# A change to a kernel

A Trainium2 kernel in Tile. Each change is traced through the code before it is run; then its result is given, and at the end why.

## The inputs

From the reference program:

~~~python
D_MODEL = 2048
BATCH = 1
SEQ = 256
DEPTH = 1
CHUNK = 64
Q_BLOCK = 128
MIX_WIDTH = D_MODEL
DIFF_HEADS = 4
DIFF_QK_DIM = 128
DIFF_V_DIM = 2 * DIFF_QK_DIM
DIFF_WIDTH = DIFF_HEADS * DIFF_V_DIM
GMLP_CHUNK = 128
GMLP_GROUPS = 8
GMLP_GROUP_DIM = 128
GMLP_WIDTH = GMLP_GROUPS * GMLP_GROUP_DIM
IN_DIM = 3 * DIFF_HEADS * 2 * DIFF_QK_DIM // 2 * 2 // 2 * 1 + 0
IN_DIM = 2 * (DIFF_HEADS * 2 * DIFF_QK_DIM) + DIFF_WIDTH + 2 * GMLP_WIDTH
NUM_BUCKETS = 32
MAX_DISTANCE = 128
FFN_HIDDEN = ((8 * D_MODEL // 3 + 255) // 256) * 256
PLE_DIM = 256
EPS = 1e-6
NEG_INF = -1e30
N_META = 16
POOL_WIDTH = D_MODEL
POOL_WINDOWS = (2, 4, 8, 16)
N_POOL_GROUPS = len(POOL_WINDOWS)
POOL_GROUP = POOL_WIDTH // N_POOL_GROUPS
CONV_WIDTH = D_MODEL
CONV_K = 3
N_BRANCHES = 2
FFN_HIDDEN_2 = ((8 * D_MODEL // 3 + 255) // 256) * 256
IN_PROJ_WIDTH = POOL_WIDTH + 3 * CONV_WIDTH + N_BRANCHES * D_MODEL
_drawn_inputs = setup_inputs
def setup_inputs(seed=0):
    out = dict(first_inputs(seed))
    for name, value in second_inputs(seed + 1).items():
        if name != "x":
            out[name + "_2"] = value
    return out
def setup_inputs(seed=0):
    import zlib
    import numpy as np
    out = dict(_drawn_inputs(seed))
    spreads = {}
    factors = {'lambda_k1': 2.957,
     'lambda_q2': 2.884,
     'gmlp_ln_b': 7.168,
     'norm_mix_g_2': 2.977,
     'b_gate_2': 8.0,
     'pool_scale_2': 30.933,
     'norm_ffn_g_2': 14.984,
     'norm_final_g_2': 7.719}
    for name, (base, spread) in spreads.items():
        noise = np.random.default_rng([zlib.crc32(name.encode()), seed]).standard_normal(out[name].shape)
        drawn = base * np.exp(spread * noise) if base else spread * noise
        out[name] = __import__('jax').numpy.asarray(drawn.astype(out[name].dtype))
    for name, factor in factors.items():
        out[name] = (out[name] * factor).astype(out[name].dtype)
    return out
~~~

## The kernel

This version passes the check below.

~~~python
import contextlib
import math
import numpy as np
import concourse.bass as bass
import concourse.tile as tile
from concourse import mybir
F32 = mybir.dt.float32
F32R = mybir.dt.float32r
I32 = mybir.dt.int32
AF = mybir.ActivationFunctionType
ALU = mybir.AluOpType
AX = mybir.AxisListType
P = 128
T = 256
D = 2048
KD = D // P
META = 16
TM = META + T
H = 4
HID = 5632
BLOCKS = (16, 16, 12)
EPS = 1e-6
NEG = -1e30
STEP = 1024
CHUNK = 2048
AHEAD = 3
RAW_BUFS = 4
COLS = {}
_n = 0
for _name, _w in (
    ("attn_g", 16), ("ffn_g", 16), ("fin_g", 16), ("mix_g2", 16), ("ffn_g2", 16),
    ("pool_s", 16), ("b_gate", 32), ("conv", 48), ("fin_g2", 16), ("subln", 2), ("lam", 4),
    ("ln_g", 8), ("ln_b", 8),
):
    COLS[_name] = (_n, _n + _w)
    _n += _w
NCOLS = _n
def plan():
    units = []
    def a(kind, w, c0, kt, k0=0, nc=256, **kw):
        units.append(dict(kind=kind, w=w, c0=c0, kt=kt, k0=k0, nc=nc, **kw))
    for j in range(2):
        a("v", "w_in", 2048 + 512 * j, 16, nc=512, j=j)
    for j in range(2):
        a("zg", "w_in", 4096 + 512 * j, 16, nc=512, j=j)
    for h in range(H):
        a("q", "w_in", 256 * h, 16, h=h)
        a("k", "w_in", 1024 + 256 * h, 16, h=h)
    for p in range(4):
        a("zu", "w_in", 3072 + 256 * p, 16, p=p)
    for p in range(8):
        a("out", "w_out", 256 * p, 16, p=p)
    t0 = 0
    for b, n in enumerate(BLOCKS):
        for p in range(n // 2):
            c = t0 * P + 256 * p
            a("w1", "ffn_w1", c, 16, p=p)
            a("w3", "ffn_w3", c, 16, p=p)
        for p in range(8):
            a("w2", "ffn_w2", 256 * p, n, k0=t0 * P, p=p, last=b == len(BLOCKS) - 1)
        t0 += n
    for p in range(8):
        a("up", "pl_w_up", 256 * p, 2, p=p)
        a("gate", "pl_w_gate", 256 * p, 16, p=p)
    for g in range(4):
        for q in range(2):
            a("u2", "w_in_2", 512 * g + 256 * q, 16, g=g, p=2 * g + q)
        for q in range(2):
            a("ga2", "w_in_2", 8192 + 512 * g + 256 * q, 16, p=2 * g + q)
        for q in range(2):
            a("pool2", "pool_w_2", 256 * q, 4, k0=512 * g, g=g, p=2 * g + q)
    for p in range(8):
        a("gc2", "w_in_2", 4096 + 256 * p, 16, p=p)
        a("v2", "w_in_2", 6144 + 256 * p, 16, p=p)
        a("gb2", "w_in_2", 2048 + 256 * p, 16, p=p)
    for p in range(8):
        a("gbr2", "w_in_2", 10240 + 256 * p, 16, p=p)
    for p in range(8):
        a("conv2", "conv_out_w_2", 256 * p, 16, p=p)
    for p in range(8):
        a("o2", "w_o_2", 256 * p, 16, p=p)
    t0 = 0
    for b, n in enumerate(BLOCKS):
        for p in range(n // 2):
            c = t0 * P + 256 * p
            a("w1b", "w_gate_up_2", c, 16, p=p)
            a("w3b", "w_gate_up_2", HID + c, 16, p=p)
        for p in range(8):
            a("w2b", "w_down_2", 256 * p, n, k0=t0 * P, p=p, last=b == len(BLOCKS) - 1)
        t0 += n
    steps = []
    for u in units:
        per = min(STEP // u["nc"], u["kt"])
        u["steps"] = u["kt"] // per
        for i in range(u["steps"]):
            steps.append(dict(u=u, i=i, kt=i * per, nk=per, size=per * u["nc"]))
    chunks = []
    for n, s in enumerate(steps):
        if n < 2 or not chunks or chunks[-1]["size"] + s["size"] > CHUNK or n == 2:
            off = chunks[-1]["off"] + P * chunks[-1]["size"] if chunks else 0
            chunks.append(dict(off=off, size=0))
        s["chunk"], s["at"] = len(chunks) - 1, chunks[-1]["size"]
        chunks[-1]["size"] += s["size"]
    return units, steps, chunks
def t5_buckets():
    rel = np.arange(-255, 128)
    n = np.abs(rel)
    edges = [8, 12, 16, 23, 32, 46, 64, 91]
    large = np.zeros_like(n) + 7
    for e in edges:
        large += n >= e
    return np.where(rel > 0, 16, 0) + np.where(n < 8, n, np.minimum(large, 15))
class Kernel:
    def __init__(self, tc, a, out):
        self.tc, self.nc, self.a, self.out = tc, tc.nc, a, out
        self.units, self.steps, self.chunks = plan()
    def col(self, name, i, n=1):
        o = COLS[name][0] + i
        return self.cols[:, o:o + n]
    def tmp(self, shape, tag, bufs=2, dt=F32):
        return self.tp.tile(shape, dt, tag=tag, name=tag, bufs=bufs)
    def misc(self):
        return self.pm.tile([P, 512], F32, tag="misc", name="misc", bufs=2)
    def rsqrt(self, m, out):
        v = self.nc.vector
        t = self.tmp([P, META], "ct", 1)[:, :m.shape[1]]
        v.tensor_scalar(t.bitcast(I32), m.bitcast(I32), 1, None, ALU.logical_shift_right)
        v.tensor_scalar(out.bitcast(I32), t.bitcast(I32), -1, 0x5F3759DF, ALU.mult, ALU.add)
        for _ in range(3):
            v.tensor_tensor(t, out, out, ALU.mult)
            v.scalar_tensor_tensor(t, t, -0.5, m, ALU.mult, ALU.mult)
            v.scalar_tensor_tensor(out, t, 1.5, out, ALU.add, ALU.mult)
    def few(self, name, n=2):
        return self.tmp([P, META], name, 2)[:, :n]
    def sums(self, parts):
        m = self.misc()
        for tt in range(2):
            for i, (x, w) in enumerate(parts):
                self.nc.tensor.matmul(m[:, 2 * tt:2 * tt + 2], x[:, tt * P:(tt + 1) * P], self.sel[:, w],
                                      start=i == 0, stop=i == len(parts) - 1)
        return m[:, 0:4].rearrange("p (t s) -> p s t", s=2)
    def root(self, m, scale):
        a, r = self.few("ca"), self.few("cr")
        self.nc.vector.tensor_scalar(a, m, scale, EPS, ALU.mult, ALU.add)
        self.rsqrt(a, r)
        return r
    def diagonal(self, r):
        d = self.tmp([P, 2, P], "dg", 2)
        for tt in range(2):
            self.nc.vector.tensor_scalar(d[:, tt], self.ident, r[:, tt:tt + 1], None, ALU.mult)
        return d
    def spread(self, d):
        m = self.misc()
        self.nc.tensor.matmul(m[:, :T].rearrange("p (a b) -> p a b", b=P), self.ones, d, start=True, stop=True)
        return m[:, :T]
    def norm_at(self, steps, parts, scale, dst):
        w = {}
        def first():
            w["m"] = self.sums(parts())
        def second():
            w["r"] = self.root(w["m"][:, 0], scale)
            w["d"] = self.diagonal(w["r"])
        def third():
            w["s"] = self.spread(w["d"])
        def fourth():
            self.nc.scalar.activation(dst, w["s"], AF.Copy)
        for n, fn in zip(steps, (first, second, third, fourth)):
            self.later(n, fn, fn is second or (fn is fourth and n > steps[2]))
        return w
    def both(self, x, w=0):
        return [(x[:, 0], w), (x[:, 1], w)]
    def square_last(self):
        sq = self.tmp([P, 2, T], "sq")
        self.nc.scalar.activation(sq, self.h[7], AF.Square)
        return sq
    def bc(self, ap, n):
        return ap.unsqueeze(1).to_broadcast([P, n, ap.shape[-1]])
    def split(self, hi, lo, src):
        self.nc.scalar.activation(hi, src, AF.Copy)
        self.nc.vector.tensor_tensor(lo, src, hi.bitcast(F32), ALU.subtract)
    def split_scaled(self, hi, lo, src, g):
        self.nc.scalar.activation(hi, src, AF.Identity, scale=g)
        self.nc.vector.scalar_tensor_tensor(lo, src, g, hi.bitcast(F32), ALU.mult, ALU.subtract)
    def xs_mv(self, kt):
        return self.xs[kt // 2][:, kt % 2]
    def gs_mv(self, kt, a=META):
        return self.gs[kt // 2][:, kt % 2, :, a:]
    def gs_x(self, p):
        return self.gs[p][:, :, :, META:]
    def split_pair(self, d, src):
        self.split(d[:, :, 0], d[:, :, 1], src)
    def load(self, c):
        ch = self.chunks[c]
        t = self.wp.tile([P, CHUNK], F32, tag="raw", name="raw", bufs=RAW_BUFS)
        n = ch["size"]
        src = self.a["w"][ch["off"]:ch["off"] + P * n].rearrange("(p l) -> p l", l=n)
        self.nc.sync.dma_start(t[:, :n], src)
        self.raw[c] = t
    def split_step(self, n):
        s = self.steps[n]
        src = self.raw[s["chunk"]][:, s["at"]:s["at"] + s["size"]]
        hi = self.wp.tile([P, STEP], F32R, tag="hi", name="hi", bufs=AHEAD + 1)[:, :s["size"]]
        lo = self.wp.tile([P, STEP], F32R, tag="lo", name="lo", bufs=AHEAD + 1)[:, :s["size"]]
        self.split(hi, lo, src)
        s["hi"] = hi.rearrange("p (k c) -> p k c", c=s["u"]["nc"])
        s["lo"] = lo.rearrange("p (k c) -> p k c", c=s["u"]["nc"])
    def acc(self):
        return self.pa.tile([P, 2, 512], F32, tag="acc", name="acc", bufs=3)
    def mm(self, n):
        s = self.steps[n]
        u = s["u"]
        if s["i"] == 0:
            u["ps"] = self.acc()
        if u is self.units[-1]:
            u.setdefault("all", []).append(s)
            return
        ps, hi, lo = u["ps"], s["hi"], s["lo"]
        kind = u["kind"]
        matmul = self.nc.tensor.matmul
        for j in range(s["nk"]):
            kt = s["kt"] + j
            first, last = kt == 0, kt == u["kt"] - 1
            if kind in ("v", "zg"):
                for tt in range(2):
                    x = self.xs_mv(kt)
                    xh, xl = (x[:, i, tt * P:(tt + 1) * P] for i in range(2))
                    matmul(ps[:, tt, :], xh, hi[:, j, :], start=first, stop=False)
                    matmul(ps[:, tt, :], xh, lo[:, j, :], start=False, stop=False)
                    matmul(ps[:, tt, :], xl, hi[:, j, :], start=False, stop=last)
                continue
            for m in range(2):
                self.mm_one(u, s, j, m)
    def mm_one(self, u, s, j, m):
        kind, ps, hi, lo = u["kind"], u["ps"], s["hi"], s["lo"]
        matmul = self.nc.tensor.matmul
        kt = s["kt"] + j
        first, last = kt == 0, kt == u["kt"] - 1
        wh = hi[:, j, m * P:(m + 1) * P]
        wl = lo[:, j, m * P:(m + 1) * P]
        if kind in ("u2", "gc2", "v2"):
            a = 0 if kind == "u2" else META - 2
            x = self.gs_mv(kt, a)
            o = ps[:, m, 0:TM - a]
            matmul(o, wh, x[:, 0, :], start=first, stop=False)
            matmul(o, wh, x[:, 1, :], start=False, stop=False)
            matmul(o, wl, x[:, 0, :], start=False, stop=last)
            return
        x = self.src[kind](u, kt)
        matmul(ps[:, m, :], wh, x, start=first, stop=False)
        matmul(ps[:, m, T:], wl, x[:, 0, :], start=False, stop=last)
    def whole(self, ps, out):
        b = self.tmp([P, 2, T], "half")
        self.nc.scalar.activation(b, ps[:, :, T:], AF.Copy)
        self.nc.vector.tensor_tensor(out, ps[:, :, :T], b, ALU.add)
    def whole_r(self, ps, out, r):
        self.whole(ps, out)
        self.nc.vector.tensor_tensor(out, out, self.bc(r, 2), ALU.mult)
    def add_residual(self, ps, p):
        h = self.h[p]
        self.nc.vector.tensor_tensor(h, ps[:, :, :T], h, ALU.add)
        self.nc.vector.tensor_tensor(h, ps[:, :, T:], h, ALU.add)
    def squares(self, p, acc):
        h = self.h[p]
        if p == 0:
            self.nc.gpsimd.tensor_tensor(acc, h, h, ALU.mult)
        else:
            sq = self.tmp([P, 2, T], "sq")
            self.nc.gpsimd.tensor_tensor(sq, h, h, ALU.mult)
            self.nc.gpsimd.tensor_tensor(acc, acc, sq, ALU.add)
    def at(self, n, fn, first=False):
        fns = self.hooks.setdefault(n, [])
        fns.insert(0 if first else len(fns), fn)
    def run(self):
        tc, nc = self.tc, self.nc
        with contextlib.ExitStack() as ctx:
            pool = lambda name, **kw: ctx.enter_context(tc.tile_pool(name=name, bufs=1, **kw))
            self.wp, self.cp, self.tp = pool("weights"), pool("const"), pool("temps")
            self.pa = pool("pacc", space=bass.MemoryType.PSUM)
            self.pm = pool("pmisc", space=bass.MemoryType.PSUM)
            ctx.enter_context(tc.manual_schedule())
            self.raw, self.hooks = {}, {}
            self.src = {}
            xs = lambda u, kt: self.xs_mv(kt)
            gs = lambda u, kt: self.gs_mv(kt)
            for k in ("q", "k", "zu", "w1", "w3", "gate", "conv2", "w1b", "w3b"):
                self.src[k] = xs
            for k in ("out", "w2", "ga2", "gb2", "gbr2", "o2", "w2b"):
                self.src[k] = gs
            self.src["up"] = lambda u, kt: self.pt[:, kt]
            self.src["pool2"] = lambda u, kt: self.xs_mv(4 * u["g"] + kt)
            self.block1 = tc.tile_pool(name="block1", bufs=1)
            self.b1 = self.block1.__enter__()
            self.prologue()
            loaded = 0
            n_steps = len(self.steps)
            for n in range(-AHEAD, n_steps):
                ahead = n + AHEAD
                if ahead < n_steps:
                    while loaded < len(self.chunks) and loaded < self.steps[ahead]["chunk"] + RAW_BUFS:
                        for fn in self.hooks.pop(("load", loaded), []):
                            fn()
                        self.load(loaded)
                        loaded += 1
                    for fn in self.hooks.pop(("split", ahead), []):
                        fn()
                    self.split_step(ahead)
                if n < 0:
                    continue
                self.n = n
                self.mm(n)
                for fn in self.hooks.pop(("mm", n), []):
                    fn()
                s = self.steps[n]
                if s["i"] == s["u"]["steps"] - 1:
                    getattr(self, "ev_" + s["u"]["kind"])(s["u"])
                for fn in self.hooks.pop(n, []):
                    fn()
            assert not self.hooks, list(self.hooks)
            self.block2.__exit__(None, None, None)
    def later(self, steps, fn, first=False):
        if steps:
            self.at(self.n + steps, fn, first)
        else:
            fn()
    def prologue(self):
        nc, a = self.nc, self.a
        cp, b1 = self.cp, self.b1
        self.cols = cp.tile([P, NCOLS], F32, name="cols")
        self.ones = cp.tile([P, P], F32, name="ones")
        self.xs = [cp.tile([P, 2, 2, T], F32R, name=f"xs{i}") for i in range(8)]
        self.gs = [cp.tile([P, 2, 2, TM], F32R, name=f"gs{i}") for i in range(8)]
        hs = [cp.tile([P, 4, T], F32, name=f"h{i}") for i in range(4)]
        self.h = [hs[i // 2][:, 2 * (i % 2):2 * (i % 2) + 2] for i in range(8)]
        self.r = cp.tile([P, TM], F32, name="r")
        self.r1 = cp.tile([P, T], F32, name="r1")
        self.acc1 = cp.tile([P, 2, T], F32, name="acc1")
        self.acc2 = cp.tile([P, 2, T], F32, name="acc2")
        self.gg = cp.tile([P, KD], F32, name="gg")
        self.gf2 = cp.tile([P, KD], F32, name="gf2")
        self.rtok = cp.tile([P, 2], F32, name="rtok")
        self.ident = cp.tile([P, P], F32, name="ident")
        self.sel = cp.tile([P, 4, 2], F32, name="sel")
        self.v = b1.tile([P, 2, 1024], F32, name="v")
        self.vn = b1.tile([P, 2, 1024], F32, name="vn")
        self.bias = b1.tile([P, H, T], F32, name="bias")
        self.wst = b1.tile([P, 8, P], F32, name="wst")
        self.bsb = b1.tile([P, 8, P], F32, name="bsb")
        self.rwb = b1.tile([P, 8, P], F32, name="rwb")
        self.subg = b1.tile([P, 2], F32, name="subg")
        self.nlam = b1.tile([P, 1], F32, name="nlam")
        nc.vector.memset(self.ones, 1.0)
        nc.vector.memset(self.sel, 1.0)
        nc.vector.memset(self.sel[:, 0, 1:2], 0.0)
        nc.vector.memset(self.sel[:, 1, 0:1], 0.0)
        nc.scalar.dma_start(self.cols, a["cols"])
        nc.scalar.activation(self.nlam, self.ones[:, 0:1], AF.Copy)
        x = a["x"].rearrange("p (k t) -> p k t", t=T)
        def load_x(p):
            nc.sync.dma_start(self.h[p], x[:, 2 * p:2 * p + 2])
        def prep_x(p):
            self.split_h(self.xs[p], p, self.col("attn_g", 2 * p, 2))
            self.squares(p, self.acc1)
        for p in range(8):
            self.at(("load", (p + 2) // 2 if p > 1 else p), lambda p=p: load_x(p))
            self.at(("split", p), lambda p=p: prep_x(p))
        def norm_x():
            w = self.norm_at((0, 1, 2, 3), lambda: self.both(self.acc1), 1.0 / D, self.r[:, META:])
            self.later(1, lambda: nc.vector.tensor_copy(self.rtok, w["r"]))
        self.at(7, lambda: self.later(1, norm_x))
        def consts1():
            nc.scalar.dma_start(self.wst, a["wst"].rearrange("p (g i) -> p g i", i=P))
            nc.scalar.dma_start(self.bsb, a["bs"].partition_broadcast(P).rearrange("p (g i) -> p g i", i=P))
        self.at(2, lambda: nc.scalar.dma_start(self.ident, a["cst"][:, 0:P]))
        self.at(8, consts1)
        self.at(12, self.consts2)
        self.at(15, self.lam)
        self.at(16, self.bias1)
        self.at(20, self.gate_rows)
        self.at(24, self.meta)
    def consts2(self):
        nc, a = self.nc, self.a
        b1 = self.b1
        self.jm = b1.tile([P, P], F32, name="jm")
        self.oh = b1.tile([P, 384], F32, tag="at", name="oh")[:32]
        self.rb = b1.tile([32, H], F32, name="rb")
        mt = b1.tile([P, 2, T], F32, tag="o", name="mt", bufs=2)
        self.mt, self.msq = (mt[:, i].rearrange("p (k t) -> p k t", t=META) for i in range(2))
        nc.scalar.dma_start(self.rb, a["rel"])
        nc.scalar.dma_start(self.oh, a["onehot"])
        nc.scalar.dma_start(self.jm, a["cst"][:, P:2 * P])
        nc.scalar.dma_start(self.mt, a["meta"].rearrange("p (k t) -> p k t", t=META))
    def lam(self):
        nc, b1 = self.nc, self.b1
        pr = b1.tile([P, 2], F32, name="lam")
        nc.vector.tensor_tensor(pr, self.col("lam", 0, 2), self.col("lam", 2, 2), ALU.mult)
        m = self.misc()
        nc.tensor.matmul(m[:, 0:2], self.ones, pr, start=True, stop=True)
        e = b1.tile([P, 2], F32, name="lame")
        nc.scalar.activation(e, m[:, 0:2], AF.Exp)
        init = 0.8 - 0.6 * math.exp(-0.0)
        nc.vector.scalar_tensor_tensor(self.nlam, e[:, 1:2], init, e[:, 0:1], ALU.subtract, ALU.subtract)
        nc.vector.tensor_scalar(self.subg, self.col("subln", 0, 2), 1.0 - init, None, ALU.mult)
        nc.vector.tensor_tensor(self.gg, self.col("fin_g", 0, KD), self.col("mix_g2", 0, KD), ALU.mult)
        nc.vector.tensor_tensor(self.gf2, self.col("fin_g", 0, KD), self.col("fin_g", 0, KD), ALU.mult)
        nc.vector.tensor_copy(self.sel[:, 2:4, 1], self.gf2[:, KD - 2:])
    def bias1(self):
        nc = self.nc
        m = self.misc()
        nc.tensor.matmul(m[:H, :384], self.rb, self.oh, start=True, stop=True)
        t = self.b1.tile([P, 384], F32, tag="att", name="tb")[:H]
        nc.scalar.activation(t, m[:H, :384], AF.Copy)
        d = self.a["scratch"]
        nc.scalar.dma_start(d, t)
        mh = self.b1.tile([P, H, T], F32, tag="qk", name="mh")
        src = bass.AP(tensor=d.tensor, offset=d.offset, ap=[[1, P], [384, H], [1, T]])
        nc.scalar.dma_start(mh, src)
        def rest():
            for i in range(2):
                m = self.misc()
                mv = m.rearrange("p (h k) -> p h k", k=T)
                nc.tensor.matmul(mv, self.jm, mh[:, 2 * i:2 * i + 2], start=True, stop=True)
                nc.scalar.activation(self.bias[:, 2 * i:2 * i + 2], mv, AF.Copy)
            nc.vector.memset(self.bias[0:64, :, 192:T], NEG)
        self.later(4, rest)
    def gate_rows(self):
        self.nc.vector.memset(self.wst[64:P, :, 0:64], 0.0)
        for i in range(2):
            m = self.misc()
            mv = m.rearrange("p (g i) -> p g i", i=P)
            self.nc.tensor.matmul(mv, self.ones, self.wst[:, 4 * i:4 * i + 4], start=True, stop=True)
            for g in range(4 * i, 4 * i + 4):
                self.nc.vector.scalar_tensor_tensor(self.rwb[:, g], mv[:, g - 4 * i], self.col("ln_b", g), self.bsb[:, g],
                                                    ALU.mult, ALU.add)
    def meta(self):
        nc = self.nc
        mt, sq = self.mt, self.msq
        nc.gpsimd.tensor_tensor(sq, mt, mt, ALU.mult)
        s = self.b1.tile([P, META], F32, name="ms")
        nc.vector.tensor_reduce(s, sq.rearrange("p k t -> p t k"), AX.X, ALU.add)
        m = self.misc()
        nc.tensor.matmul(m[:, :META], self.ones, s, start=True, stop=True)
        a = self.few("ca", META)
        nc.vector.tensor_scalar(a, m[:, :META], 1.0 / D, EPS, ALU.mult, ALU.add)
        self.rsqrt(a, self.r[:, :META])
        g = self.col("mix_g2", 0, KD)
        nc.vector.tensor_tensor(sq, mt, g.unsqueeze(2).to_broadcast([P, KD, META]), ALU.mult)
        for i in range(8):
            d = self.gs[i][:, :, :, :META]
            s = sq[:, 2 * i:2 * i + 2]
            nc.gpsimd.tensor_copy(d[:, :, 0], s)
            nc.gpsimd.tensor_tensor(d[:, :, 1], s, d[:, :, 0].bitcast(F32), ALU.subtract)
    def ev_v(self, u):
        def out():
            for tt in range(2):
                self.nc.scalar.activation(self.v[:, tt, 512 * u["j"]:512 * u["j"] + 512], u["ps"][:, tt], AF.Copy,
                                          scale=self.rtok[:, tt:tt + 1])
        if u["j"] == 0:
            self.later(3, out)
        else:
            out()
    def ev_zg(self, u):
        nc, j = self.nc, u["j"]
        if j == 0:
            self.st = [self.b1.tile([P, 2, 6], F32, name=f"st{tt}") for tt in range(2)]
        for tt in range(2):
            g = self.vn[:, tt, 512 * j:512 * j + 512]
            nc.scalar.activation(g, u["ps"][:, tt], AF.Gelu_apprx_tanh, scale=self.rtok[:, tt:tt + 1])
            nc.vector.bn_stats(self.st[tt][:, j], g)
        if j == 0:
            return
        mv = self.b1.tile([P, 2, 2], F32, name="mv")
        for tt in range(2):
            nc.vector.bn_aggr(mv[:, tt], self.st[tt].rearrange("p a b -> p (a b)"))
        r = self.root(mv[:, :, 1], 1.0)
        for tt in range(2):
            t = self.vn[:, tt]
            nc.vector.tensor_scalar(t, t, mv[:, tt, 0:1], r[:, tt:tt + 1], ALU.subtract, ALU.mult)
    def whole_pool(self, ps, out):
        self.whole(ps, out)
        self.nc.gpsimd.tensor_tensor(out, out, self.bc(self.r[:, META:], 2), ALU.mult)
    def ev_q(self, u):
        self.qk = self.b1.tile([P, 4, T], F32, tag="qk", name="qk")
        self.whole_pool(u["ps"], self.qk[:, 0:2])
    def ev_k(self, u):
        qk, h = self.qk, u["h"]
        self.whole_pool(u["ps"], qk[:, 2:4])
        self.attention(qk, h)
    def attention(self, qk, h):
        nc = self.nc
        v, s, t = nc.vector, nc.scalar, nc.tensor
        b1 = self.b1
        q, k = qk[:, 0:2], qk[:, 2:4]
        parts = ((0, P), (P, 384))
        w = {}
        def scores():
            s0 = self.misc()[:, :2 * P].rearrange("p (m k) -> p m k", k=P)
            s1 = self.misc().rearrange("p (m k) -> p m k", k=T)
            for m in range(2):
                t.matmul(s0[:, m], q[:, m, :P], k[:, m, :P], start=True, stop=True)
            for m in range(2):
                t.matmul(s1[:, m], q[:, m, P:], k[:, m], start=True, stop=True)
            w["s"] = s0, s1
        def softmax():
            lg = w["lg"] = b1.tile([P, 2, 384], F32, tag="lg", name="lg")
            mx, sm = (b1.tile([P, 4], F32, tag=g, name=g) for g in ("mx", "sm"))
            w["mx"], w["sm"] = mx, sm
            b = self.bias[:, h]
            for i, (a, e) in enumerate(parts):
                v.scalar_tensor_tensor(lg[:, :, a:e], w["s"][i], P ** -0.5, self.bc(b[:, P:] if i == 0 else b, 2),
                                       ALU.mult, ALU.add)
                v.tensor_reduce(mx[:, 2 * i:2 * i + 2], lg[:, :, a:e], AX.X, ALU.max)
            v.tensor_scalar(mx, mx, -1.0, None, ALU.mult)
        def exps():
            lg, mx, sm = w["lg"], w["mx"], w["sm"]
            for i, (a, e) in enumerate(parts):
                for m in range(2):
                    c = slice(2 * i + m, 2 * i + m + 1)
                    s.activation(lg[:, m, a:e], lg[:, m, a:e], AF.Exp, bias=mx[:, c], accum_out=sm[:, c])
        def mix():
            lg, sm = w["lg"], w["sm"]
            v.reciprocal(sm, sm)
            at = w["at"] = b1.tile([P, 384], F32, tag="at", name="at")
            for i, (a, e) in enumerate(parts):
                s0, s1 = (sm[:, 2 * i + m:2 * i + m + 1] for m in range(2))
                v.tensor_scalar(s1, s1, self.nlam, None, ALU.mult)
                v.tensor_scalar(at[:, a:e], lg[:, 0, a:e], s0, None, ALU.mult)
                v.scalar_tensor_tensor(at[:, a:e], lg[:, 1, a:e], s1, at[:, a:e], ALU.mult, ALU.add)
        def turn():
            m = w["t"] = self.misc()
            for i in range(3):
                t.transpose(m[:, i * P:(i + 1) * P], w["at"][:, i * P:(i + 1) * P], self.ident)
        def turned():
            w["att"] = b1.tile([P, 384], F32, tag="att", name="att")
            s.activation(w["att"], w["t"][:, :384], AF.Copy)
        def values():
            m = w["v"] = self.misc().rearrange("p (e t) -> p e t", t=T)
            for e in range(2):
                c = slice(256 * h + P * e, 256 * h + P * (e + 1))
                t.matmul(m[:, e], self.v[:, 0, c], w["att"][:, :T], start=True, stop=False)
                t.matmul(m[:, e, P:], self.v[:, 1, c], w["att"][:, T:], start=False, stop=True)
        def squares():
            w["o"] = b1.tile([P, 2, T], F32, tag="o", name="o", bufs=2)
            w["sq"] = self.tmp([P, 2, T], "sq")
            s.activation(w["sq"], w["v"], AF.Square)
            for e in range(2):
                s.activation(w["o"][:, e], w["v"][:, e], AF.Identity, scale=self.subg[:, e:e + 1])
            w["r"] = b1.tile([P, T], F32, tag="ro", name="ro")
            self.norm_at((3, 5, 6, 7) if h < H - 1 else (2, 3, 4, 5), lambda: self.both(w["sq"]), 0.5 / P, w["r"])
        def scale():
            nc.gpsimd.tensor_tensor(w["o"], w["o"], self.bc(w["r"], 2), ALU.mult)
        def part():
            self.split_pair(self.gs_x(h), w["o"])
        end = 2 if h < H - 1 else 0
        for n, fn in ((2, scores), (3, softmax), (4, exps), (5, mix), (6, turn), (7, turned), (8, values),
                      (9, squares), (14 + end, scale), (16 + end, part)):
            self.later(n, fn, fn in (softmax, turned, squares))
    def ev_zu(self, u):
        nc, p = self.nc, u["p"]
        v = nc.vector
        m = self.misc().rearrange("p (g t) -> p g t", t=T)
        for g in range(2):
            for tt in range(2):
                gg = 2 * p + g
                nc.tensor.matmul(m[:, g, tt * P:(tt + 1) * P], self.vn[:, tt, gg * P:(gg + 1) * P], self.wst[:, gg],
                                 start=True, stop=True)
        z = self.tmp([P, 2, T], "e1")
        self.whole_r(u["ps"], z, self.r[:, META:])
        nc.scalar.activation(z, z, AF.Gelu_apprx_tanh)
        def gate():
            st = self.tmp([P, 2, T], "e2")
            for g in range(2):
                gg = 2 * p + g
                v.scalar_tensor_tensor(st[:, g].rearrange("p (n i) -> p n i", i=P),
                                       m[:, g].rearrange("p (n i) -> p n i", i=P), self.col("ln_g", gg),
                                       self.bc(self.rwb[:, gg], 2), ALU.mult, ALU.add)
            v.tensor_tensor(z, z, st, ALU.mult)
            self.split_pair(self.gs_x(4 + p), z)
        self.later(1, gate, True)
    def ev_out(self, u):
        p = u["p"]
        self.opened(u, "ffn_g")
        if p == 7:
            self.block1.__exit__(None, None, None)
            self.block2 = self.tc.tile_pool(name="block2", bufs=1)
            self.b2 = self.block2.__enter__()
            self.pt = self.b2.tile([P, 2, 2, T], F32R, name="pt")
            self.ga = self.b2.tile([P, KD, T], F32, name="ga")
            self.gb = self.b2.tile([P, KD, T], F32, name="gb")
            self.later(20, self.load_p)
    def opened(self, u, g):
        p = u["p"]
        self.add_residual(u["ps"], p)
        if p == 7:
            sq = self.square_last()
            self.norm_at((1, 2, 3, 3), lambda: self.both(self.acc1) + self.both(sq), 1.0 / D, self.r1)
        else:
            self.squares(p, self.acc1)
        self.split_h(self.xs[p], p, self.col(g, 2 * p, 2))
    def split_h(self, d, p, g):
        for k in range(2):
            self.split_scaled(d[:, k, 0], d[:, k, 1], self.h[p][:, k], g[:, k:k + 1])
    def load_p(self):
        pf = self.b2.tile([P, 2, TM], F32, tag="u", name="pf", bufs=2)[:, :, :T]
        self.nc.scalar.dma_start(pf, self.a["p"].rearrange("p (k t) -> p k t", t=T))
        self.later(8, lambda: self.split_pair(self.pt, pf))
    def ev_w1(self, u):
        t = self.tmp([P, 2, T], "e1")
        self.whole_r(u["ps"], t, self.r1)
        self.sl = self.tmp([P, 2, T], "e2")
        self.nc.scalar.activation(self.sl, t, AF.Silu)
    def ev_w3(self, u):
        nc, sl = self.nc, self.sl
        nc.gpsimd.tensor_tensor(sl, sl, self.bc(self.r1, 2), ALU.mult)
        t = self.tmp([P, 2, T], "e1")
        self.whole(u["ps"], t)
        nc.vector.tensor_tensor(t, t, sl, ALU.mult)
        self.split_pair(self.gs_x(u["p"]), t)
    def ev_w2(self, u):
        p = u["p"]
        self.add_residual(u["ps"], p)
        if u["last"]:
            self.split_pair(self.xs[p], self.h[p])
    def ev_up(self, u):
        self.upt = self.b2.tile([P, 2, TM], F32, tag=f"w{u['p'] % 2}", name="up")[:, :, :T]
        self.whole(u["ps"], self.upt)
    def ev_gate(self, u):
        nc, p = self.nc, u["p"]
        h = self.h[p]
        t = self.tmp([P, 2, T], "e1")
        self.whole(u["ps"], t)
        nc.scalar.activation(t, t, AF.Sigmoid)
        nc.vector.tensor_tensor(t, t, self.upt, ALU.mult)
        nc.vector.tensor_tensor(h, h, t, ALU.add)
        if p == 7:
            self.norms2(self.square_last())
        self.split_h(self.gs_x(p), p, self.gg[:, 2 * p:2 * p + 2])
        if p == 7:
            return
        sq = self.acc1 if p == 0 else self.tmp([P, 2, T], "sq")
        nc.gpsimd.tensor_tensor(sq, h, h, ALU.mult)
        if p:
            nc.gpsimd.tensor_tensor(self.acc1, self.acc1, sq, ALU.add)
        def weigh():
            for k in range(2):
                c = self.gf2[:, 2 * p + k:2 * p + k + 1]
                if p == 0:
                    nc.vector.tensor_scalar(self.acc2[:, k], sq[:, k], c, None, ALU.mult)
                else:
                    nc.vector.scalar_tensor_tensor(self.acc2[:, k], sq[:, k], c, self.acc2[:, k], ALU.mult, ALU.add)
        if p:
            self.later(2, weigh)
        else:
            weigh()
    def norms2(self, sq):
        v, w = self.nc.vector, {}
        def first():
            w["m"] = self.sums(self.both(self.acc1, 0) + self.both(self.acc2, 1) + [(sq[:, 0], 2), (sq[:, 1], 3)])
        def second():
            a, r = self.few("ca", 4), self.few("cr", 4)
            v.tensor_scalar(a[:, 0:2], w["m"][:, 0], 1.0 / D, EPS, ALU.mult, ALU.add)
            v.tensor_scalar(a[:, 2:4], a[:, 0:2], EPS, None, ALU.mult)
            v.scalar_tensor_tensor(a[:, 2:4], w["m"][:, 1], 1.0 / D, a[:, 2:4], ALU.mult, ALU.add)
            self.rsqrt(a, r)
            w["d"] = [self.diagonal(r[:, 2 * i:2 * i + 2]) for i in (1, 0)]
        def third():
            for d, r in zip(w["d"], (self.r[:, META:], self.r1)):
                self.nc.scalar.activation(r, self.spread(d), AF.Copy)
        for i, fn in enumerate((first, second, third)):
            self.later(2 + i, fn)
        def residual(p):
            for k in range(2):
                h = self.h[p][:, k]
                v.scalar_tensor_tensor(h, h, self.col("fin_g", 2 * p + k), self.r1, ALU.mult, ALU.mult)
        for p in range(8):
            self.later(6 + 3 * p, lambda p=p: residual(p))
    def ev_u2(self, u):
        self.later(2 if u["p"] == 0 else 0, lambda: self.pool_sums(u))
    def pool_sums(self, u):
        nc, p, g = self.nc, u["p"], u["g"]
        s = self.b2.tile([P, 2, TM], F32, tag="u", name="u", bufs=2)
        nc.vector.tensor_tensor(s, u["ps"][:, :, :TM], self.bc(self.r, 2), ALU.mult)
        cur, lo = s, 0
        for i in range(g + 1):
            d = 1 << i
            lo += d
            new = self.b2.tile([P, 2, TM], F32, tag=f"w{i % 2}", name=f"w{i % 2}", bufs=1)
            a = META if i == g else lo
            nc.gpsimd.tensor_tensor(new[:, :, a:], cur[:, :, a:], cur[:, :, a - d:TM - d], ALU.add)
            cur = new
        def finish():
            t = self.tmp([P, 2, T], "e1")
            nc.vector.scalar_tensor_tensor(t, cur[:, :, META:], 1.0 / (1 << (g + 1)), s[:, :, META:],
                                           ALU.mult, ALU.subtract)
            self.split_pair(self.xs[p], t)
        self.later(3, finish)
    def gates(self, u, dst, c0):
        p = u["p"]
        t = self.tmp([P, 2, T], "e1")
        self.whole_r(u["ps"], t, self.r[:, META:])
        for k in range(2):
            self.nc.scalar.activation(dst[:, 2 * p + k], t[:, k], AF.Sigmoid, bias=self.col("b_gate", c0 + 2 * p + k))
    def ev_ga2(self, u):
        self.gates(u, self.ga, 0)
    def ev_gbr2(self, u):
        self.gates(u, self.gb, KD)
    def ev_pool2(self, u):
        p = u["p"]
        t = self.tmp([P, 2, T], "e1")
        self.whole(u["ps"], t)
        for k in range(2):
            g = self.ga[:, 2 * p + k]
            self.nc.vector.scalar_tensor_tensor(g, t[:, k], self.col("pool_s", 2 * p + k), g, ALU.mult, ALU.mult)
    def ev_gc2(self, u):
        self.gc = self.b2.tile([P, 2, TM], F32, tag="u", name="gc", bufs=2)[:, :, META - 2:]
        self.nc.vector.tensor_tensor(self.gc, u["ps"][:, :, :T + 2], self.bc(self.r[:, META - 2:], 2), ALU.mult)
    def ev_v2(self, u):
        nc, p, c = self.nc, u["p"], self.gc
        nc.gpsimd.tensor_tensor(c, c, self.bc(self.r[:, META - 2:], 2), ALU.mult)
        nc.vector.tensor_tensor(c, u["ps"][:, :, :T + 2], c, ALU.mult)
        y = self.y = self.tmp([P, 2, T], "e2")
        for k in range(2):
            w = [self.col("conv", 16 * i + 2 * p + k) for i in range(3)]
            nc.scalar.activation(y[:, k], c[:, k, 0:T], AF.Identity, scale=w[0])
            for i in (1, 2):
                nc.vector.scalar_tensor_tensor(y[:, k], c[:, k, i:i + T], w[i], y[:, k], ALU.mult, ALU.add)
        nc.gpsimd.tensor_tensor(y, y, self.bc(self.r[:, META:], 2), ALU.mult)
    def ev_gb2(self, u):
        t = self.tmp([P, 2, T], "e1")
        self.whole(u["ps"], t)
        self.nc.vector.tensor_tensor(t, t, self.y, ALU.mult)
        self.split_pair(self.xs[u["p"]], t)
    def ev_conv2(self, u):
        p, v = u["p"], self.nc.vector
        t = self.tmp([P, 2, T], "e1")
        self.whole(u["ps"], t)
        v.tensor_tensor(t, t, self.gb[:, 2 * p:2 * p + 2], ALU.mult)
        v.tensor_tensor(t, t, self.ga[:, 2 * p:2 * p + 2], ALU.add)
        self.split_pair(self.gs_x(p), t)
    def ev_o2(self, u):
        self.opened(u, "ffn_g2")
    ev_w1b, ev_w3b = ev_w1, ev_w3
    def ev_w2b(self, u):
        p = u["p"]
        if u is self.units[-1]:
            self.finish(u)
            return
        self.add_residual(u["ps"], p)
        if not u["last"]:
            return
        self.squares(p, self.acc1)
        if p < 7:
            self.later(2, lambda: self.scale_out(p))
    def finish(self, u):
        nc, p = self.nc, u["p"]
        h, ps = self.h[p], u["ps"]
        m = self.misc()[:, :T]
        m = [self.misc()[:, :2] for _ in range(2)]
        def total(x, **kw):
            for tt in range(2):
                nc.tensor.matmul(m[tt], x[:, tt * P:(tt + 1) * P], self.sel[:, 0], **kw)
        sq = []
        for k in range(2):
            for s in u["all"]:
                for j in range(s["nk"]):
                    self.mm_one(u, s, j, k)
            if k == 0:
                total(self.acc1[:, 0], start=True, stop=False)
                total(self.acc1[:, 1], start=False, stop=False)
            nc.vector.tensor_tensor(h[:, k], ps[:, k, :T], h[:, k], ALU.add)
            nc.vector.tensor_tensor(h[:, k], ps[:, k, T:], h[:, k], ALU.add)
            sq.append(self.tmp([P, 2, T], "sq")[:, 0])
            nc.scalar.activation(sq[k], h[:, k], AF.Square)
        for k in range(2):
            total(sq[k], start=False, stop=k == 1)
        a, r = self.few("ca"), self.few("cr")
        for tt in range(2):
            nc.vector.tensor_scalar(a[:, tt:tt + 1], m[tt][:, 0:1], 1.0 / D, EPS, ALU.mult, ALU.add)
        self.rsqrt(a, r)
        self.scale_out(p)
        m = self.spread(self.diagonal(r))
        out = self.out.rearrange("p (k t) -> p k t", t=T)
        for p in range(8):
            h = self.h[p]
            nc.vector.tensor_tensor(h, h, self.bc(m, 2), ALU.mult)
            (nc.sync if p % 2 else nc.scalar).dma_start(out[:, 2 * p:2 * p + 2], h)
    def scale_out(self, p):
        for k in range(2):
            h = self.h[p][:, k]
            self.nc.scalar.activation(h, h, AF.Identity, scale=self.col("fin_g2", 2 * p + k))
def feature_major(x):
    t, f = x.shape
    return np.ascontiguousarray(x.T.reshape(f // P, P, t).transpose(1, 0, 2)).reshape(P, -1)
def columns(*vectors):
    return np.concatenate([v.reshape(-1, P).T for v in vectors], axis=1)
def kernel(**inputs):
    import concourse.bacc as bacc
    from concourse.bass_utils import run_bass_kernel_spmd
    i = {n: np.asarray(v) for n, v in inputs.items()}
    flat = {n: i[n].reshape(-1, i[n].shape[-1]) for n in i}
    _, steps, _ = plan()
    chunks = {}
    for s in steps:
        u, k0 = s["u"], (s["u"]["k0"] + s["kt"] * P)
        w = flat[u["w"]][k0:k0 + s["nk"] * P, u["c0"]:u["c0"] + u["nc"]]
        w = w.reshape(s["nk"], P, u["nc"]).transpose(1, 0, 2).reshape(P, -1)
        chunks.setdefault(s["chunk"], []).append(w)
    w = np.concatenate([np.concatenate(chunks[c], axis=1).ravel() for c in sorted(chunks)])
    eye = np.eye(P, dtype=np.float32)
    onehot = np.zeros((32, 384), np.float32)
    buckets = t5_buckets()
    onehot[buckets, np.arange(len(buckets))] = 1.0
    arrays = {
        "w": w,
        "cols": columns(*(i[n] for n in (
            "attn_norm_g", "ffn_norm_g", "final_norm_g", "norm_mix_g_2", "norm_ffn_g_2", "pool_scale_2", "b_gate_2",
            "conv_w_2", "norm_final_g_2", "subln_g", "lambda_q1", "lambda_q2", "lambda_k1", "lambda_k2",
            "gmlp_ln_g", "gmlp_ln_b"))),
        "x": feature_major(i["x"][0]),
        "p": feature_major(i["p"][0, 0]),
        "meta": feature_major(i["meta_tokens_2"]),
        "wst": np.ascontiguousarray(i["gmlp_ws"][0].transpose(2, 0, 1)).reshape(P, -1),
        "bs": i["gmlp_b"].reshape(-1),
        "cst": np.concatenate([eye, eye[::-1]], axis=1),
        "onehot": onehot,
        "rel": i["rel_bias"],
    }
    nc = bacc.Bacc("TRN2", target_bir_lowering=False, num_devices=1, dynamic_dma_scratch_size=1024)
    args, feed = {}, {}
    for n, v in arrays.items():
        feed["in_" + n] = np.ascontiguousarray(v)
        args[n] = nc.dram_tensor("in_" + n, v.shape, mybir.dt.from_np(v.dtype), kind="ExternalInput").ap()
    out = nc.dram_tensor("out", (P, KD * T), F32, kind="ExternalOutput").ap()
    with tile.TileContext(nc) as tc:
        with tc.tile_pool(name="dram", bufs=1, space=bass.MemoryType.DRAM) as dp:
            args["scratch"] = dp.tile([H, 384], F32, name="scratch")
            Kernel(tc, args, out).run()
    r = run_bass_kernel_spmd(nc, [feed], core_ids=[0])
    o = r.results[0]["out"].reshape(P, KD, T).transpose(2, 1, 0)
    return np.ascontiguousarray(o).reshape(1, T, D)
~~~

## The check

Each version is built for the chip and then run in the instruction-level simulator with its race detector on. The run must end, and the outputs must be finite and agree with the reference within bounds. A version can fail by a data race, a semaphore race, a deadlock, NaN or inf, wrong values, a read of memory that it has not written, or a refusal by the build. The simulator fills memory that was never written with NaN and refuses most reads of bytes that still belong to an earlier tile. Tile gives a tile its slot at its first write; tiles of one tag take their slots in the order in which the code first writes them, while other ready work may be reordered; a deadlock over slots is found when the kernel is built.

## Change 1, to the kernel above

~~~diff
--- before.py
+++ after.py
@@ -39,13 +39,10 @@
     units = []
     def a(kind, w, c0, kt, k0=0, nc=256, **kw):
         units.append(dict(kind=kind, w=w, c0=c0, kt=kt, k0=k0, nc=nc, **kw))
-    for j in range(2):
-        a("v", "w_in", 2048 + 512 * j, 16, nc=512, j=j)
-    for j in range(2):
-        a("zg", "w_in", 4096 + 512 * j, 16, nc=512, j=j)
-    for h in range(H):
-        a("q", "w_in", 256 * h, 16, h=h)
-        a("k", "w_in", 1024 + 256 * h, 16, h=h)
+    for n, (kind, j) in enumerate((("v", 0), ("v", 1), ("zg", 0), ("zg", 1))):
+        a(kind, "w_in", (2048 if kind == "v" else 4096) + 512 * j, 16, nc=512, j=j)
+        a("q", "w_in", 256 * n, 16, h=n)
+        a("k", "w_in", 1024 + 256 * n, 16, h=n)
     for p in range(4):
         a("zu", "w_in", 3072 + 256 * p, 16, p=p)
     for p in range(8):
@@ -54,7 +51,7 @@
     for b, n in enumerate(BLOCKS):
         for p in range(n // 2):
             c = t0 * P + 256 * p
-            a("w1", "ffn_w1", c, 16, p=p)
+            a("w1", "ffn_w1", c, 16, p=p, last=False)
             a("w3", "ffn_w3", c, 16, p=p)
         for p in range(8):
             a("w2", "ffn_w2", 256 * p, n, k0=t0 * P, p=p, last=b == len(BLOCKS) - 1)
@@ -83,7 +80,7 @@
     for b, n in enumerate(BLOCKS):
         for p in range(n // 2):
             c = t0 * P + 256 * p
-            a("w1b", "w_gate_up_2", c, 16, p=p)
+            a("w1b", "w_gate_up_2", c, 16, p=p, last=b == len(BLOCKS) - 1 and p == n // 2 - 1)
             a("w3b", "w_gate_up_2", HID + c, 16, p=p)
         for p in range(8):
             a("w2b", "w_down_2", 256 * p, n, k0=t0 * P, p=p, last=b == len(BLOCKS) - 1)
@@ -123,13 +120,21 @@
         return self.pm.tile([P, 512], F32, tag="misc", name="misc", bufs=2)
     def rsqrt(self, m, out):
         v = self.nc.vector
-        t = self.tmp([P, META], "ct", 1)[:, :m.shape[1]]
+        t = self.few("ct", m.shape[1])
         v.tensor_scalar(t.bitcast(I32), m.bitcast(I32), 1, None, ALU.logical_shift_right)
         v.tensor_scalar(out.bitcast(I32), t.bitcast(I32), -1, 0x5F3759DF, ALU.mult, ALU.add)
         for _ in range(3):
             v.tensor_tensor(t, out, out, ALU.mult)
             v.scalar_tensor_tensor(t, t, -0.5, m, ALU.mult, ALU.mult)
             v.scalar_tensor_tensor(out, t, 1.5, out, ALU.add, ALU.mult)
+    def rsqrt_table(self, m, out):
+        v = self.nc.vector
+        t = self.few("ct")
+        self.nc.scalar.activation(out, m, AF.Sqrt)
+        v.reciprocal(out, out)
+        v.tensor_tensor(t, out, out, ALU.mult)
+        v.scalar_tensor_tensor(t, t, -0.5, m, ALU.mult, ALU.mult)
+        v.scalar_tensor_tensor(out, t, 1.5, out, ALU.add, ALU.mult)
     def few(self, name, n=2):
         return self.tmp([P, META], name, 2)[:, :n]
     def sums(self, parts):
@@ -364,19 +369,19 @@
             self.at(("load", (p + 2) // 2 if p > 1 else p), lambda p=p: load_x(p))
             self.at(("split", p), lambda p=p: prep_x(p))
         def norm_x():
-            w = self.norm_at((0, 1, 2, 3), lambda: self.both(self.acc1), 1.0 / D, self.r[:, META:])
+            w = self.norm_at((0, 1, 2, 2), lambda: self.both(self.acc1), 1.0 / D, self.r[:, META:])
             self.later(1, lambda: nc.vector.tensor_copy(self.rtok, w["r"]))
         self.at(7, lambda: self.later(1, norm_x))
         def consts1():
             nc.scalar.dma_start(self.wst, a["wst"].rearrange("p (g i) -> p g i", i=P))
             nc.scalar.dma_start(self.bsb, a["bs"].partition_broadcast(P).rearrange("p (g i) -> p g i", i=P))
         self.at(2, lambda: nc.scalar.dma_start(self.ident, a["cst"][:, 0:P]))
-        self.at(8, consts1)
-        self.at(12, self.consts2)
-        self.at(15, self.lam)
-        self.at(16, self.bias1)
-        self.at(20, self.gate_rows)
-        self.at(24, self.meta)
+        self.at(4, self.consts2)
+        self.at(9, self.bias1)
+        self.at(12, self.lam)
+        self.at(20, consts1)
+        self.at(30, self.meta)
+        self.at(34, self.gate_rows)
     def consts2(self):
         nc, a = self.nc, self.a
         b1 = self.b1
@@ -545,37 +550,39 @@
             for e in range(2):
                 s.activation(w["o"][:, e], w["v"][:, e], AF.Identity, scale=self.subg[:, e:e + 1])
             w["r"] = b1.tile([P, T], F32, tag="ro", name="ro")
-            self.norm_at((3, 5, 6, 7) if h < H - 1 else (2, 3, 4, 5), lambda: self.both(w["sq"]), 0.5 / P, w["r"])
+            self.norm_at((2, 3, 4, 5), lambda: self.both(w["sq"]), 0.5 / P, w["r"])
         def scale():
             nc.gpsimd.tensor_tensor(w["o"], w["o"], self.bc(w["r"], 2), ALU.mult)
         def part():
             self.split_pair(self.gs_x(h), w["o"])
-        end = 2 if h < H - 1 else 0
-        for n, fn in ((2, scores), (3, softmax), (4, exps), (5, mix), (6, turn), (7, turned), (8, values),
-                      (9, squares), (14 + end, scale), (16 + end, part)):
+        for n, fn in ((2, scores), (3, softmax), (4, exps), (5, mix), (6, turn), (7, turned), (9, values),
+                      (10, squares), (15, scale), (16, part)):
             self.later(n, fn, fn in (softmax, turned, squares))
     def ev_zu(self, u):
         nc, p = self.nc, u["p"]
         v = nc.vector
-        m = self.misc().rearrange("p (g t) -> p g t", t=T)
-        for g in range(2):
-            for tt in range(2):
-                gg = 2 * p + g
-                nc.tensor.matmul(m[:, g, tt * P:(tt + 1) * P], self.vn[:, tt, gg * P:(gg + 1) * P], self.wst[:, gg],
-                                 start=True, stop=True)
         z = self.tmp([P, 2, T], "e1")
-        self.whole_r(u["ps"], z, self.r[:, META:])
-        nc.scalar.activation(z, z, AF.Gelu_apprx_tanh)
+        self.whole_pool(u["ps"], z)
+        w = {}
+        def products():
+            nc.scalar.activation(z, z, AF.Gelu_apprx_tanh)
+            m = w["m"] = self.misc().rearrange("p (g t) -> p g t", t=T)
+            for g in range(2):
+                for tt in range(2):
+                    gg = 2 * p + g
+                    nc.tensor.matmul(m[:, g, tt * P:(tt + 1) * P], self.vn[:, tt, gg * P:(gg + 1) * P],
+                                     self.wst[:, gg], start=True, stop=True)
         def gate():
             st = self.tmp([P, 2, T], "e2")
             for g in range(2):
                 gg = 2 * p + g
                 v.scalar_tensor_tensor(st[:, g].rearrange("p (n i) -> p n i", i=P),
-                                       m[:, g].rearrange("p (n i) -> p n i", i=P), self.col("ln_g", gg),
+                                       w["m"][:, g].rearrange("p (n i) -> p n i", i=P), self.col("ln_g", gg),
                                        self.bc(self.rwb[:, gg], 2), ALU.mult, ALU.add)
             v.tensor_tensor(z, z, st, ALU.mult)
             self.split_pair(self.gs_x(4 + p), z)
-        self.later(1, gate, True)
+        self.later(1, products)
+        self.later(2, gate, True)
     def ev_out(self, u):
         p = u["p"]
         self.opened(u, "ffn_g")
@@ -608,6 +615,8 @@
         self.whole_r(u["ps"], t, self.r1)
         self.sl = self.tmp([P, 2, T], "e2")
         self.nc.scalar.activation(self.sl, t, AF.Silu)
+        if u["last"]:
+            self.nc.scalar.activation(self.rtok[:, 0:1], self.ones[:, 0:1], AF.Sqrt)
     def ev_w3(self, u):
         nc, sl = self.nc, self.sl
         nc.gpsimd.tensor_tensor(sl, sl, self.bc(self.r1, 2), ALU.mult)
@@ -775,7 +784,7 @@
         a, r = self.few("ca"), self.few("cr")
         for tt in range(2):
             nc.vector.tensor_scalar(a[:, tt:tt + 1], m[tt][:, 0:1], 1.0 / D, EPS, ALU.mult, ALU.add)
-        self.rsqrt(a, r)
+        self.rsqrt_table(a, r)
         self.scale_out(p)
         m = self.spread(self.diagonal(r))
         out = self.out.rearrange("p (k t) -> p k t", t=T)
~~~

### Trace

1. Hunks in order.
 - `plan` interleaves v/zg with q/k; kinds, weights and slices are unchanged.
 - w1 and w1b units gain `last`.
 - `rsqrt` takes `ct` from `few`, so 2 buffers.
 - New `rsqrt_table` uses Sqrt, a reciprocal and one refinement.
 - `norm_x` does its third and fourth parts at one step.
 - The constants' hooks move: consts2 4, bias1 9, lam 12, consts1 20, meta 30, gate_rows 34.
 - Attention offsets: values 9, squares 10, scale 15, part 16, norm (2,3,4,5).
 - `ev_zu` uses `whole_pool`, with products one step later and gate two steps later (misc, e1, e2).
 - `ev_w1` writes `rtok[:, 0:1]` when `last`.
 - `finish` calls `rsqrt_table`.

2. Step numbers. A v or zg unit has `per = min(1024 // 512, 16)` = 2, so 8 steps. A 256-column unit with `kt` 16 has 4 steps. So v0 is 0-7, q0 8-11, k0 12-15, v1 16-23, q1 24-27, k1 28-31, zg0 32-39, q2 40-43, k2 44-47, zg1 48-55, q3 56-59, k3 60-63, zu0..zu3 64-79, and out starts at 80. The host packs weights from the same `plan()`, so offsets agree with the device.

3. Is r ready for the first q? `norm_x` runs at 8: sums at 8. `second` at 9 is inserted ahead of bias1, and the rtok copy is appended after both, so `w["r"]` exists. At 10 the list is [v0's `out`, third, fourth]. `fourth` has `n > steps[2]` false (2 > 2), so it is appended behind `third` and finds `w["s"]`. `out` at 10 reads rtok, written at 9. `ev_q` at 11 reads `self.r[:, META:]`, written at 10. This closes. The acc ring of 3 holds v0 until 10, q0 until 11, and k0 from 12, which also fits.

4. Is v ready for values? h0 and h1 read columns 0-511 of `self.v`, written at 10; their values run at 24 and 40. h2 and h3 read 512-1023, written by v1 at 23; their values run at 56 and 72. The line `c = slice(256 * h + P * e, ...)` closes it.

5. Constants against their readers. bias1 at 9 reads rb and oh, loaded at 4. lam at 12 writes nlam and subg, read at 20 and 25. The bias table is filled by `rest` at 9 + 4 = 13 and read by softmax at 18. meta at 30 reads mt, loaded at 4. gate_rows at 34 follows the wst/bsb loads at 20, and zu first uses them at 68. Values are all produced first.

6. The shared tags of block1 need a separate look, since that pool has `bufs=1`.
 - "at": oh is last read at 9, next written by mix at 20.
 - "att": tb is read by the scratch DMA at 9, next written at 22.
 - "o" (2 slots): mt until 30, o of h0 from 25, o of h1 from 41. This fits.
 - "qk": bias1 writes `mh = self.b1.tile([P, H, T], F32, tag="qk", name="mh")` by DMA at 9. The matmuls in `rest`, at 13, still read `mh[:, 2 * i:2 * i + 2]`. `ev_q` of q0, at 11, makes `self.b1.tile([P, 4, T], F32, tag="qk", name="qk")`, first written by the VectorE add in `whole`. Before the change q0 ended at 35 and `rest` ran at 20, so the two lives were apart. Now the second tile is written in code between the first tile's write and its last reads.

7. Can that wait be met? The VectorE add at 11 needs the only "qk" slot, released after the `rest` matmuls at 13. On TensorE those come behind lam's matmul at 12, `matmul(m[:, 0:2], self.ones, pr, ...)`. Its pr comes from a VectorE `tensor_tensor` at 12, behind the waiting add. The Trainium skill gives VectorE a strict FIFO, and TensorE's matmuls run in program order. In code order the ring closes: add waits for the `rest` matmuls, which wait for lam's matmul, which waits for pr, which waits for the add.

8. Could reordering open the ring? `rest` does not use q0's data; it needs jm, mh and two misc tiles. If the builder moved the add past lam and `rest`, the slot would become free. The run is under `tc.manual_schedule()`, and the hooks carry `first` flags that place reads of a misc tile ahead of the next misc write, as though written order binds. The printed lines do not settle how far work may move there, so some chance remains that the add is deferred.

9. The misc ring (2 slots) in code order. Sums 8, bias1 9, spread 10, lam 12, `rest` 13 twice, scores 17 twice with softmax reading at 18. Then turn 21/22, values 24/25, sums 27/28, spread 29. At 30 the order is [fourth, meta, scale], so spread is read before meta's misc. At 34 softmax is inserted ahead of gate_rows. Last head: scores 65/66, zu0 products 68, gate first at 69 and then turn. Values and zu1 products are both at 72, read at 73. Sums 75, with `second` first at 76 ahead of zu2 products; gate first at 77 and then spread. No third live misc occurs.

10. Attention tail. h0's scale at 30 follows fourth. h3's fourth and scale are at 78 and part at 79; out reads gs[3] from step 81. zu3's gate at 81 writes gs[7], first read at 83. z under "e1" lives from 67 to 69 and the next from 71, inside 2 buffers. `whole_pool` puts only SBUF operands on GpSimd, which is legal.

11. Remaining additions. `few` gives [P, 2] views in `rsqrt_table`; the Sqrt input is positive through EPS, and one refinement follows. `u["last"]` exists on every w1 and w1b unit. rtok's last real reader is zg1 at 55, so the dummy Sqrt overwrites nothing live. The extra ct buffer is 64 bytes of payload per partition. All close.

12. Weighing. Values, ranges and misc order hold. The one fault is the single "qk" slot: mh lives across 9-13 while q0 writes its successor at 11, and lam at 12 ties VectorE to TensorE. It would be met when the build allots slots, as a deadlock, unless the add is moved behind `rest`. The forecast is a deadlock over slots.

Verdict before the run: it deadlocks (chance of passing: 20 in 100).

### Result

The version deadlocked.

~~~text
DeadlockException: Deadlock detected!
Tile qk_476 (needed by I-479, InstTensorTensor from kernel.py::259) is waiting for a slot of tag 'qk' (without tag= or offset=, a tile's tag is its name) of pool 'block1' (bufs=1); all of that tag's slots are held by mh_426.
Tile raw_513 (needed by I-514, InstDMACopy from kernel.py::202) is waiting for a slot of tag 'raw' (without tag= or offset=, a tile's tag is its name) of pool 'weights' (bufs=4); all of that tag's slots are held by raw_303, raw_337, raw_381, raw_454.
If the tiles on a line above must be live at the same time, raise bufs= for their tag or give some of them another tag.
  line 842, in kernel: with tile.TileContext(nc) as tc:
~~~

## Trying a fix

Steps 6 and 7 found it: qk_476, needed by I-479 at line 259, is q0's tile, and mh_426 holds the one slot. The hook `self.at(9, self.bias1)` set it off; a repair must finish `rest` before step 11.

~~~diff
--- before.py
+++ after.py
@@ -378,5 +378,5 @@
         self.at(2, lambda: nc.scalar.dma_start(self.ident, a["cst"][:, 0:P]))
         self.at(4, self.consts2)
-        self.at(9, self.bias1)
+        self.at(6, self.bias1)
         self.at(12, self.lam)
         self.at(20, consts1)
~~~

With `bias1` at 6, `rest` runs at 10, so the last reads of mh precede the qk write at 11 and lam at 12. rb, oh and jm are loaded from 4. Both misc tiles of `rest` are read at once, ahead of the spread at 10, and no space is added. The raw wait should be only a consequence. The remaining risk is a later slot conflict that this deadlock hid. Chance of passing: 88 in 100.

The patched version passed the check.

The run confirms that ending `rest` at 10 frees the slot for `ev_q` at 11; the patched version was not run on a chip. It cures the fault for the check and keeps the change, but leaves two steps instead of five between the loads at 4 and `bias1`. "a repair must finish `rest` before step 11" is too strong: mh could take other storage, such as the tag "lg", first written at 18, whose slot would have to grow from 768 to 1024 elements per partition. That use of the tag "lg" was not run.

## Why change 1 failed

A slot passes on only after the last reader of its holder, and tiles of one tag are first written in code order. A first write placed before the last read of the slot's holder therefore has to wait, and the wait never ends if that read itself waits for the write, through data, another slot or the order of an engine's work. Placing the write after that read in code order avoids such a ring. The rule comes from the stated behaviour of the build. Before the change q0 ended at 35 and `rest` ran at 20, which kept the two lives apart.

On a chip. The build stops while the instructions are being ordered, so no program exists and nothing reaches a chip.

The trace in hindsight. Step 6 decided the case, and its numbers hold. The ring of step 7 through lam's matmul and pr is not confirmed: the message names only the held slot, so that link is likely at most. Step 8 left open whether the add could be moved behind `rest`; the deadlock shows that it was not. How far work may move under `manual_schedule` is not printed.

The deadlock tested neither the misc order of step 9 nor the tails of step 10. The patched version moves the misc tiles of `bias1` to 6 and those of `rest` to 10, keeps the other hooks and offsets of the change, and passed with them together.

To carry over. When units are reordered or hooks moved in a manually scheduled kernel, list for each tag every tile with its first write and last read, tiles with other names under that tag included. Look for a first write that falls, in code order, before the last read of the tile that must free its slot; with one buffer that is its direct predecessor. Where one does, move one of the two, raise `bufs=` for the tag, give one of the tiles another tag or other storage, or show that the read does not wait, through data, slots or engine order, for that write.
